# A change to a kernel

A Trainium2 kernel in raw Bass. Each change is traced through the code before it is run; then its result is given, and at the end why.

## The inputs

From the reference program:

~~~python
D_MODEL = 1024
BATCH = 1
SEQ = 512
DEPTH = 2
DEC_BATCH = 8
DEC_SEQ = 16
PAST_LEN = 128
CHUNK = 64
EPS = 1e-6
BRANCHES = 4
A_HEADS = 8
A_KV_HEADS = 2
A_GROUP = A_HEADS // A_KV_HEADS
A_HEAD_DIM = 64
WINDOW = 128
A_WIN_CHUNKS = WINDOW // CHUNK
A_SCALE = A_HEAD_DIM ** -0.5
N_BUCKETS = 32
MAX_DISTANCE = 128
POOL_WINDOWS = (2, 4, 8, 16)
POOL_GROUPS = 4
POOL_GROUP_DIM = 128
POOL_WIDTH = POOL_GROUPS * POOL_GROUP_DIM
POOL_HIST = max(POOL_WINDOWS) - 1
C_HEADS = 8
C_Q_RANK = 256
C_KV_RANK = 128
C_NOPE_DIM = 64
C_ROPE_DIM = 32
C_V_DIM = 64
C_SCALE = (C_NOPE_DIM + C_ROPE_DIM) ** -0.5
ROPE_BASE = 10000.0
Q_BLOCK = 128
CONV_WIDTH = 512
CONV_K = 31
D_FF = -(-8 * D_MODEL // (3 * 256)) * 256
IN_SIZES = (A_HEADS * A_HEAD_DIM, A_KV_HEADS * A_HEAD_DIM, A_KV_HEADS * A_HEAD_DIM, POOL_WIDTH,
            C_Q_RANK, C_KV_RANK, C_ROPE_DIM, 2 * CONV_WIDTH, BRANCHES * D_MODEL)
IN_COLS = sum(IN_SIZES)
kernel_name = 'hybrid_streaming_encoder_step'
~~~

The reference program's inputs, by name, type and shape:

~~~text
x_prompt: float32 [1, 512, 1024]
x_sample: float32 [8, 16, 1024]
cache_mla_ckv: float32 [2, 8, 128, 128]
cache_mla_kpe: float32 [2, 8, 128, 32]
cache_swa_k: float32 [2, 8, 128, 2, 64]
cache_swa_v: float32 [2, 8, 128, 2, 64]
state_pool: float32 [2, 8, 15, 512]
state_conv: float32 [2, 8, 30, 512]
norm_mix: float32 [2, 1024]
norm_ffn: float32 [2, 1024]
norm_final: float32 [1024]
w_in: float32 [2, 1024, 6816]
swa_sinks: float32 [2, 8]
rel_bias: float32 [32, 8]
w_o_a: float32 [2, 512, 1024]
w_pool: float32 [2, 4, 128, 128]
pool_scale: float32 [2, 512]
w_o_b: float32 [2, 512, 1024]
c_q_norm: float32 [2, 256]
w_uq: float32 [2, 256, 768]
c_kv_norm: float32 [2, 128]
w_uk: float32 [2, 128, 512]
w_uv: float32 [2, 128, 512]
w_o_c: float32 [2, 512, 1024]
conv_w: float32 [2, 31, 512]
conv_b: float32 [2, 512]
conv_ln_g: float32 [2, 512]
conv_ln_b: float32 [2, 512]
w_o_d: float32 [2, 512, 1024]
w_out: float32 [2, 1024, 1024]
w_ff_gate: float32 [2, 1024, 2816]
w_ff_up: float32 [2, 1024, 2816]
w_ff_down: float32 [2, 2816, 1024]
~~~

## The kernel

This version passes the check below. Parts that the changes do not touch are left out, as marked.

~~~python
import math
from contextlib import ExitStack
import concourse.bass as bass
import numpy as np
from concourse import mybir
F32 = mybir.dt.float32
F32R = mybir.dt.float32r
ACT = mybir.ActivationFunctionType
ALU = mybir.AluOpType
AX = mybir.AxisListType
P = 128
L = 2
# ... lines 13 to 96 left out
FF_FLOW = (("gate", 0), ("up", 0), ("gate", 1), ("up", 1), ("gate", 2), ("up", 2),
           ("gate", 3), ("downs", (0, 1, 2)), ("up", 3), ("gate", 4), ("up", 4), ("gate", 5), ("up", 5),
           ("gate", 6), ("downs", (3, 4, 5)), ("up", 6), ("gate", 7), ("up", 7), ("gate", 8), ("up", 8),
           ("gate", 9), ("downs", (6, 7, 8)), ("up", 9), ("gate", 10), ("up", 10), ("units", 18, 4))
# ... lines 101 to 103 left out
POOL_OPS = {"gate": (0, 3), "up": (0, 3), "down": (0, 3, 4, 6)}
class Operand:
    def __init__(self, load, start, cols, summed, pool, count, quad):
        self.load, self.start, self.cols, self.summed = load, start, cols, summed
# ... lines 108 to 111 left out
class Quad:
    def __init__(self, kind, n, index, nk, pair=None, out=None, pairs=None):
        self.kind, self.n, self.index, self.nk = kind, n, index, nk
        self.pair, self.out, self.pairs = pair, out, pairs
        self.g = 0
        self.before = self.after = None
def _ff_operands():
    ops, loads, quads, units = [], [], [], []
    pool = dve = 0
    def add(load, start, cols, by_pool, summed=None, quad=None):
# ... lines 122 to 128 left out
        ops.append(Operand(load, start, cols, summed, by_pool, pool if by_pool else dve, quad))
# ... lines 130 to 135 left out
    def quad(q):
        by_pool = range(RING) if q.g == 0 else POOL_OPS[q.kind]
# ... lines 138 to 140 left out
        for i, (load, start, summed) in enumerate(((a, 0, None), (a + 1, HW, F_SUM3), (a, 0, F_SUM2), (a + 1, 0, None),
                                                   (a, HW, F_SUM1), (a + 1, 0, F_SUM4), (a + 1, HW, None))):
            add(load, start, cols, i in by_pool, summed, q)
    q = d = 0
    last = None
    for step in FF_FLOW:
        new = []
        if step[0] in ("gate", "up"):
            new.append(Quad(step[0], len(ops), q, 4, pair=step[1]))
            q += 1
        elif step[0] == "downs":
            for i in range(KT // 2):
                new.append(Quad("down", len(ops) + 7 * i, d, len(step[1]), out=i, pairs=step[1]))
# ... lines 154 to 157 left out
        for v in new:
            v.g, v.before = len(quads), last
            if last is not None:
                last.after = v
# ... lines 162 to 164 left out
FF_OPS, FF_LOADS, FF_QUADS, FF_UNITS, N_POOL, N_DVE, N_PAIRED, N_DOWNS = _ff_operands()
N_QUADS, N_FF_UNITS = len(FF_QUADS), len(FF_UNITS)
GATE_UP = {(v.pair, v.kind): v for v in FF_QUADS if v.kind != "down"}
DOWNS = {(v.pairs, v.out): v for v in FF_QUADS if v.kind == "down"}
USES = FF_G0 + N_FF_UNITS // 2
N_FULL = sum(1 for a in FF_LOADS if a.tiles * a.halves == KT)
N_DOWN3 = sum(1 for a in FF_LOADS if a.halves == 2) - 2 * N_PAIRED
class Signal:
    def __init__(self, sem, per_layer, credit=0):
        self.sem, self.per, self.credit = sem, per_layer, credit
    def at(self, layer, k):
        return layer * self.per + (k + self.credit)
def encoder(nc, io):
    ctx = ExitStack()
    with ctx:
# ... lines 180 to 184 left out
        at = 0
        h_hi, at = sb("h_hi", [P, KT, T], F32R, at)
        h_lo, at = sb("h_lo", [P, KT, T], F32R, at)
# ... lines 188 to 202 left out
        x, at = sb("x", [P, KT, T], F32, at)
        ident, at = sb("ident", [P, P], F32, at)
        ones, at = sb("ones", [P, P], F32, at)
        dup, at = sb("dup", [64, P], F32, at)
        cs, at = sb("cos_sin", [P, T], F32, at)
        bias_p_at = at
        bias_p, at = sb("bias_prompt", [P, 4, P], F32, at)
        bias_s, at = sb("bias_sample", [P, SKEYS], F32, at)
        vec, at = sb("vec", [P, NVEC], F32, at)
        gfin, at = sb("gain_final", [P, KT], F32, at)
        gmix, at = sb("gain_mix", [P, L * KT], F32, at)
        pinv, at = sb("pool_first", [P, 4, 16], F32, at)
        eps, at = sb("eps", [P, 1], F32, at)
        unused, at = sb("unused", [P, 1], F32, at)
        rcol, at = sb("rstd_tokens", [P, T // P], F32, at)
        sg, at = sb("gate", [P, T], F32, at)
        t2a, at = sb("prod0", [P, T], F32, at)
        t2b, at = sb("prod1", [P, T], F32, at)
        t2 = [t2a, t2b]
        sq_at = at
        sq0, at = sb("square0", [P, T], F32, at)
        sq1, at = sb("square1", [P, T], F32, at)
        sq = [sq0, sq1]
        rstd_at = at
        rstd, at = sb("rstd", [P, T], F32, at)
        ff_at = at
        wuq, at = sb("w_uq", [P, 2, NH * P], F32, at)
        wuk, at = sb("w_uk", [P, NH, P], F32, at)
        wuv, at = sb("w_uv", [P, NH * 64], F32, at)
        wpl_at = at
        wpl, at = sb("w_pool", [P, 4, P], F32, at)
        kTs_at = at
        kTs, at = sb("k_sample", [P, NB, SKEYS], F32, at)
        Vs_at = at
        Vs, at = sb("v_sample", [SKEYS, NB, P], F32, at)
        ccT, at = sb("ckv_cache_t", [P, NB, PAST], F32, at)
        cct, at = sb("ckv_cache_tok", [P, NB, P], F32, at)
        kpc, at = sb("kpe_cache", [P, NB, PAST], F32, at)
        ntk, at = sb("ckv_new_tok", [P, NB, P], F32, at)
# ... lines 242 to 310 left out
        gb, fb = [sg, t2a], [t2b, sq1]
# ... lines 312 to 332 left out
        G = [ctx.enter_context(nc.psum_tensor(f"gemm{s}", [P, 2, 512], F32)) for s in range(2)]
# ... lines 334 to 430 left out
        gate_raw = signal("gate_scaled", N_PAIRED)
        gate_sum = signal("gate_sum_scaled", N_PAIRED)
# ... lines 433 to 478 left out
        def ff_operand(n):
            op = FF_OPS[n]
            if op.summed in (None, F_SUM1):
                src = raw[op.load % 4][:, op.start:op.start + op.cols]
            else:
                src = weight_sum(op.quad, op.summed)
# ... lines 485 to 510 left out
        def _(eng):
# ... lines 512 to 520 left out
            for l in range(L):
# ... lines 522 to 560 left out
                    for s in range(2):
                        unit(i * 2 + (A_UNITS + KT + s), s, layer_of(io["ws_proj"], l * M_PAIRS + i * 2 + s), 4 * P)
                def merge_units(first, last):
                    with eng.Fori(first, last) as i:
                        unit(i * 2 + A_UNITS, 0, layer_of(io["ws_gate"], l * M_PAIRS + i), UW)
                        unit(i * 2 + (A_UNITS + 1), 1, layer_of(io["ws_proj"], l * M_PAIRS + i), 4 * P)
                merge_units(KT, KT + 5)
                eng.wait_ge(o_split.sem, o_split.at(l, 8))
                eng.dma_start(wukt[:, :], one("w_ukt")).then_inc(wukt_loaded.sem, 16)
                merge_units(KT + 5, M_PAIRS)
                with eng.Fori(0, KT // 2) as i:
                    for s in range(2):
                        unit(i * 2 + (A_UNITS + 2 * M_PAIRS + s), s,
                             layer_of(io["ws_out"], l * KT + i * 2 + s), UW)
                full, down, last = l * N_FULL, l * N_DOWN3, l * KT
                for r, load in enumerate(FF_LOADS):
                    if r < 2:
                        eng.wait_ge(w_split.sem, w_split.at(l, 2 * UNITS - 2 + 2 * r))
                    elif r < 4:
                        eng.wait_ge(unit_done.sem, unit_done.at(l, UNITS - 1))
                    else:
                        eng.wait_ge(lo_pool.sem, lo_pool.at(l, FF_LOADS[r - 4].pool))
                        if FF_LOADS[r - 4].dve:
                            eng.wait_ge(lo_dve.sem, lo_dve.at(l, FF_LOADS[r - 4].dve))
                    width = load.tiles * load.halves * P
                    if width == UW:
                        dst, src, full = raw[r % 4][:, :], layer_of(io["ws_ff"], full), full + 1
                    elif load.halves == 2:
                        dst = raw[r % 4][:, :].rearrange("p (b c) -> p b c", b=2)[:, :, 0:load.tiles * P]
                        src = layer_of(io["ws_fq"], down).rearrange("p (b c) -> p b c", b=2)
                        down += 1
                    else:
                        dst, src, last = raw[r % 4][:, 0:width], layer_of(io["ws_fd"], last), last + 1
                    eng.dma_start(dst, src).then_inc(ff_loaded[r % 4].sem, 16)
            for out in (hist_out, kv_out, outs):
                eng.wait_ge(out.sem, out.at(L, 0))
            for s in range(2):
                eng.wait_ge(final_out[s], 16 * KT // 2)
        @block.gpsimd
        def _(eng):
            eng.sem_inc(w_split.sem, w_split.credit)
            eng.sem_inc(lo_pool.sem, lo_pool.credit)
            for l in range(L):
                def split(pair, s, width):
                    eng.wait_ge(w_loaded[s].sem, w_loaded[s].at(l, pair * 16 + 16))
                    for part, cols in enumerate(parts(width)):
                        done = unit_done if part else part_done
                        eng.wait_ge(done.sem, done.at(l, pair * 2 + (s - 1)))
                        eng.sem_inc(passed["pool"], 1)
                        eng.tensor_copy(w_hi[s][:, cols], w_raw[s][:, cols]).then_inc(w_high.sem, 1)
                        eng.wait_ge(w_high.sem, w_high.at(l, pair * 4 + (2 * s + part + 1)))
                        eng.tensor_tensor(w_lo[s][:, cols], w_raw[s][:, cols],
                                          w_hi[s][:, cols].bitcast(F32), ALU.subtract).then_inc(w_split.sem, 1)
                def pairs(first, count, w0, w1):
                    with eng.Fori(0, count) as i:
                        split(i + first, 0, w0)
                        split(i + first, 1, w1)
                pairs(0, A_UNITS // 2, UW, UW)
                pairs(A_UNITS // 2, KT // 2, UW, UW)
                pairs(A_UNITS // 2 + KT // 2, KT // 2, 4 * P, 4 * P)
                pairs(A_UNITS // 2 + KT, M_PAIRS - KT, UW, 4 * P)
                pairs(A_UNITS // 2 + M_PAIRS, KT // 2, UW, UW)
                def operand_low(n):
                    if n < len(FF_OPS) and FF_OPS[n].pool:
                        src, hi, lo = ff_operand(n)
                        eng.wait_ge(op_high.sem, op_high.at(l, n + 1))
                        eng.tensor_tensor(lo, src, hi.bitcast(F32), ALU.subtract).then_inc(lo_pool.sem, 1)
                lo_half, hi_half = halves[0][1], halves[1][1]
                def quad(v):
                    gate, pair = v.kind == "gate", v.pair
                    def value(k, t, cols):
                        eng.wait_ge(gate_act.sem, gate_act.at(l, 4 * pair + k))
                        eng.tensor_tensor(gb[t][:, cols], gb[t][:, cols], rstd[:, cols], ALU.mult)\
                           .then_inc(gate_done.sem, 1)
                    def summed(k, t):
                        eng.wait_ge(p_sum.sem, p_sum.at(l, 2 * v.index + k))
                        eng.tensor_tensor(gb[t][:, hi_half], gb[t][:, hi_half], rstd[:, hi_half], ALU.mult)\
                           .then_inc(gate_sum.sem, 1)
                    for i in range(5, 10):
                        operand_low(v.n + i)
# ... lines 641 to 649 stand in the diff
                        value(3, 0, hi_half)
                        value(4, 1, lo_half)
                for n in range(RING):
                    operand_low(n)
                for step in FF_FLOW:
                    if step[0] in ("gate", "up"):
                        quad(GATE_UP[step[1], step[0]])
                    elif step[0] == "downs":
                        for i in range(KT // 2):
                            quad(DOWNS[step[1], i])
                    else:
                        for n in range(FF_UNITS[0] + RING, len(FF_OPS)):
                            operand_low(n)
        @block.tensor
        def _(eng):
            eng.sem_inc(unit_done.sem, unit_done.credit)
            eng.sem_inc(part_done.sem, part_done.credit)
            eng.sem_inc(op_done.sem, op_done.credit)
            eng.wait_ge(first_loaded, 16 * 5)
            eng.matmul(B[7][0:NH, 0:RELW], relb[:, :], hot[:, :], start=True, stop=True).then_inc(rel_product, 1)
            eng.wait_ge(rel_copied, 1)
            def busy(n, bank=7):
                for _ in range(n):
                    eng.matmul(B[bank][:, 0:P], ones[:, :], ones[:, :], start=True, stop=True)
            busy(10, 6)
            def product(l, unit, dst, s, k, kk, hi, lo, first=True, last=True):
                if k in (0, CUT):
                    eng.wait_ge(w_split.sem, w_split.at(l, unit * 2 + (2 if k else 1)))
                wh, wl = w_hi[s][:, k * P:(k + 1) * P], w_lo[s][:, k * P:(k + 1) * P]
                for part, (w, r) in enumerate(((wh, hi), (wh, lo), (wl, hi))):
                    for hf, cols in halves:
                        mm = eng.matmul(dst[:, hf, 0:HALF], w, r[k][:, cols] if r in (xu_hi, xu_lo) else r[:, k, cols],
                                        start=first and k == 0 and part == 0,
                                        stop=last and k == kk - 1 and part == 2)
                if k == CUT - 1:
                    mm.then_inc(part_done.sem, 1)
                if k == kk - 1:
                    mm.then_inc(unit_done.sem, 1)
            def products(l, unit, dst, s, kk, hi, lo, first=True, last=True, ready=None):
                for k in range(kk):
                    if ready:
                        ready(k)
                    product(l, unit, dst, s, k, kk, hi, lo, first, last)
            def layer_norm_sum(l, a):
                eng.wait_ge(sq_added.sem, sq_added.at(l, a * (KT - 1)))
                bank = fill(l, ("nsum", a))
                for j in range(T // P):
                    mm = eng.matmul(bank[:, j:j + 1], ssum[:, j * P:(j + 1) * P], ones[:, 0:1], start=True, stop=True)
                mm.then_inc(side.sem, 1)
            def spread_factor(l, a):
                for g, first, last in spreads:
                    eng.wait_ge(spread_ready.sem, spread_ready.at(l, 2 * a + g + 1))
                    bank = fill(l, ("norm", a, g))
                    eng.matmul(bank[:, 0:(last - first) * P], ones[:, :], t2b[:, first * P:last * P],
                               start=True, stop=True).then_inc(side.sem, 1)
            def fill(l, name):
                _, bank, k = BANK[name]
                eng.wait_ge(b_free[bank].sem, b_free[bank].at(l, k))
                return B[bank]
            for l in range(L):
                def psum(s, use):
                    eng.wait_ge(g_free[s].sem, g_free[s].at(l, 2 * use))
                def h_tile(first):
                    return lambda k: eng.wait_ge(h_ready.sem, h_ready.at(l, first + k + 1))
                for u in range(RAW_UNITS[l]):
                    psum(u % 2, u // 2)
                    for k in range(KT):
                        if u == 0:
                            eng.wait_ge(xu_ready.sem, xu_ready.at(l, k + 1))
                            if l and k == KT // 2:
                                layer_norm_sum(l, 0)
                            if l and k == KT - 1:
                                spread_factor(l, 0)
                        elif l == 0 and u == 2 and k == 0:
                            layer_norm_sum(l, 0)
                        elif l == 0 and u == 2 and k == 3:
                            spread_factor(l, 0)
                        product(l, u, G[u % 2], u % 2, k, KT, xu_hi, xu_lo)
                for u in range(RAW_UNITS[l], 6):
                    psum(u % 2, u // 2)
# ... lines 730 to 1079 left out
                def block_product(v, i, dst, name, fresh):
                    tiles, wh, wl = weights(v.n + i)
                    for k in range(tiles):
                        if v.kind == "down":
# ... lines 1084 to 1095 left out
                def quad(v):
# ... lines 1097 to 1099 left out
                    elif b.kind == "gate":
                        eng.wait_ge(gate_raw.sem, gate_raw.at(l, 2 * b.pair + 1))
                    elif b.kind == "up":
# ... lines 1103 to 1111 left out
                    elif b.kind == "down":
                        eng.wait_ge(x_add.sem, x_add.at(l, 6 * b.index + 1))
                    elif b.kind == "up":
# ... lines 1115 to 1131 left out
                for step in FF_FLOW:
                    if step[0] in ("gate", "up"):
# ... lines 1134 to 1159 left out
        def _(eng):
# ... lines 1161 to 1210 left out
            for l in range(L):
# ... lines 1212 to 1454 left out
                    bank = filled(eng, l, ("Sv", b))
                    eng.activation(oTs[:, :, NQ * b:NQ * b + NQ], heads(bank[:, 0:P]), ACT.Copy)\
                       .then_inc(freed(("Sv", b)), 1)
                def prompt_high(t):
                    if t == 0:
                        evacuated(eng, l, ("Cv", NH - 2))
                        evacuated(eng, l, ("Cv", NH - 1))
                        eng.wait_ge(unit_done.sem, unit_done.at(l, A_UNITS + 2 * KT * BRANCH_C))
                    eng.activation(o_hi[:, t, 0:NP], cout[:, t, 0:NP], ACT.Copy).then_inc(latent_high.sem, 1)
                c_exp(4 * NH, ("Ss", 0), SK)
                for b in range(NB):
                    if b + 1 < NB:
                        c_exp(4 * NH + b + 1, ("Ss", b + 1), SK)
                    if 1 <= b <= 4:
                        prompt_high(b - 1)
                    bank = filled(eng, l, ("St", b))
                    eng.activation(PT[b % 2][:, 0:2 * P], bank[:, 0:2 * P], ACT.Copy).then_inc(freed(("St", b)), 1)
                    if b:
                        s_out(b - 1)
                s_out(NB - 1)
                bank = filled(eng, l, "Su")
                eng.activation(o_hi[:, :, NP:T], bank[:, :].rearrange("p (t q) -> p t q", t=4), ACT.Copy)\
                   .then_inc(latent_high.sem, 1)
                eng.wait_ge(outs.sem, outs.at(l, 16 * 4))
                for s in range(2):
                    with eng.Fori(4 * s, 4 * s + 4) as m:
                        merge_gate(m + 3 * KT)
                        eng.wait_ge(merged.sem, merged.at(l, m + (3 * KT + 1)))
                        eng.activation(m_hi[:, bass.ds(m, 1), :], macc[:, bass.ds(m, 1), :], ACT.Copy)\
                           .then_inc(hi_ready.sem, 1)
                    tiles = slice(4 * s, 4 * s + 4)
                    eng.wait_ge(h_ready.sem, h_ready.at(l, KT + 4 * s + 4))
                    eng.wait_ge(x_parked.sem, x_parked.at(l, 16))
                    eng.dma_start(x[:, tiles, :], io["x_park"][:, tiles, :]).then_inc(x_back[s].sem, 16)
                def x_added(k, p0):
                    eng.wait_ge(g_free[k % 2].sem, g_free[k % 2].at(l, 2 * (p0 + k // 2) + 2))
                def cast(n):
                    op = FF_OPS[n]
                    if n >= RING:
                        eng.wait_ge(op_done.sem, op_done.at(l, n - RING + 1))
                    if op.summed is None:
                        eng.wait_ge(ff_loaded[op.load % 4].sem, ff_loaded[op.load % 4].at(l, 16 * (op.load // 4 + 1)))
                    else:
                        eng.wait_ge(t_made.sem, t_made.at(l, 4 * op.quad.g + op.summed + 1))
                    src, hi, _ = ff_operand(n)
                    eng.activation(hi, src, ACT.Copy).then_inc(op_high.sem, 1)
                lo_half, hi_half = halves[0][1], halves[1][1]
                def copied(src, dst):
                    eng.activation(dst, src, ACT.Copy).then_inc(p_copy.sem, 1)
                def act_hi(k):
                    gain = vec[:, V_GFFN + k:V_GFFN + k + 1]
                    eng.activation(hu_hi[:, k, lo_half], x[:, k, lo_half], ACT.Copy, scale=gain).then_inc(s_high.sem, 1)
                    eng.wait_ge(s_made.sem, s_made.at(l, sum_count(S3, k)))
                    eng.activation(s_hi[S3][:, k, :], s_sum[S3][:, k, :], ACT.Copy, scale=gain).then_inc(s_high.sem, 1)
                def sum_hi(name, k):
                    eng.wait_ge(s_made.sem, s_made.at(l, sum_count(name, k - 4)))
                    eng.activation(s_hi[name][:, k - 4, :], s_sum[name][:, k - 4, :], ACT.Copy).then_inc(s_high.sem, 1)
                sqrt_table()
                for k in range(KT):
                    x_added(k, A_UNITS // 2 + M_PAIRS)
                    if k < 4:
                        square_x(l, 0, k)
                        act_hi(k)
                    else:
                        gain = vec[:, V_GFFN + k:V_GFFN + k + 1]
                        eng.activation(t2b[:, HALF * (k % 2):HALF * (k % 2) + HALF], x[:, k, hi_half], ACT.Copy,
                                       scale=gain).then_inc(a_gained.sem, 1)
                        eng.activation(hu_hi[:, k, :], x[:, k, :], ACT.Copy, scale=gain).then_inc(s_high.sem, 1)
                        if k == KT - 1:
                            eng.wait_ge(op_done.sem, op_done.at(l, FF_QUADS[0].n + 1))
                            copied(QX, QY)
                        sum_hi(S2, k)
                        square_x(l, 0, k)
                        sum_hi(S1, k)
                        sum_hi(S4, k)
                    if k == 6:
                        for n in range(RING - 1):
                            cast(n)
                    elif k == 7:
                        cast(RING - 1)
                eng.wait_ge(ln_scaled.sem, ln_scaled.at(l, 4))
                def silu_block(value):
                    eng.activation(value, value, ACT.Silu).then_inc(gate_act.sem, 1)
                def f_high(t, src, slot):
                    eng.wait_ge(ff_value.sem, ff_value.at(l, t + 1))
                    eng.activation(f_slot(slot)[0], src, ACT.Copy).then_inc(ff_high.sem, 1)
                def block_high_made(pair, name):
                    if name == A11:
                        eng.wait_ge(up_first.sem, up_first.at(l, pair + 1))
                        src = fb[0][:, lo_half]
                    elif name == A22:
                        eng.wait_ge(up_second.sem, up_second.at(l, pair + 1))
                        src = fb[1][:, hi_half]
                    elif name == A12:
                        eng.wait_ge(ff_value.sem, ff_value.at(l, 2 * pair + 2))
                        src = fb[1][:, lo_half]
                    else:
                        eng.wait_ge(block_sum.sem, block_sum.at(l, block_count(pair, name, SUMS)))
                        src = f_sum_value[pair, name][:, :]
                    eng.activation(f_hi[pair, name][:, :], src, ACT.Copy).then_inc(block_high.sem, 1)
                def quad(v):
                    n, b, gate = v.n, v.before, v.kind == "gate"
                    split = v.kind == "up" and v.pair in SPLIT_PAIRS
                    follows = b is not None and b.kind == "up" and b.pair in SPLIT_PAIRS
                    def done(i):
                        eng.wait_ge(op_done.sem, op_done.at(l, n + i + 1))
                    if b is not None:
# ... lines 1562 to 1567 stand in the diff
                    if b is not None and b.kind == "down":
                        eng.wait_ge(x_add.sem, x_add.at(l, 6 * b.index + 5))
                    elif b is not None and b.kind == "up":
                        eng.wait_ge(ff_value.sem, ff_value.at(l, 2 * b.pair + 1))
                    elif b is not None:
# ... lines 1573 to 1578 stand in the diff
                    elif b is not None and b.kind == "up":
                        eng.wait_ge(ff_value.sem, ff_value.at(l, 2 * b.pair + 2))
                    elif b is not None:
                        eng.wait_ge(gate_raw.sem, gate_raw.at(l, 2 * b.pair + 2))
                    copied(QY, QV)
                    copied(QY, u2)
                    cast(n + 7)
                    done(3)
                    if b is None:
                        factor_tokens(l, 1)
                    cast(n + 8)
                    if follows:
                        for name in (S3, S1, S2, S4):
                            block_high_made(b.pair, name)
                    done(4)
                    copied(QV, u4)
                    if b is None:
                        factor_spread(l, 1)
                    if gate:
                        eng.wait_ge(gate_raw.sem, gate_raw.at(l, 2 * v.pair + 1))
                        silu_block(gb[0][:, lo_half])
                    cast(n + 9)
                    if split:
                        block_high_made(v.pair, A11)
                    done(5)
                    cast(n + 10)
                    if gate:
                        eng.wait_ge(gate_sum.sem, gate_sum.at(l, 2 * v.pair + 1))
                        silu_block(gb[1][:, hi_half])
                    if split:
# ... lines 1609 to 1619 stand in the diff
                u = 0
                for step in FF_FLOW:
                    if step[0] in ("gate", "up"):
                        quad(GATE_UP[step[1], step[0]])
                        continue
                    if step[0] == "downs":
                        for i in range(KT // 2):
                            quad(DOWNS[step[1], i])
                        continue
                    for m in range(KT):
                        for part in range(2):
                            if FF_UNITS[u] + part + RING < len(FF_OPS):
                                cast(FF_UNITS[u] + part + RING)
                        x_added(m, USES - KT // 2)
                        square_x(l, 1, m)
                        if l + 1 < L:
                            x_high(l + 1, m)
                        u += 1
                sqrt_table()
            x_ready(L)
            eng.wait_ge(t_ready.sem, t_ready.at(L, 0))
            row_factor(L, 0)
            for k in range(KT):
                eng.wait_ge(final_t, k + 1)
                eng.dma_start(io["o_y"][k], x[:, k, :]).then_inc(final_out[k % 2], 16)
        @block.vector
        def _(eng):
            for s in range(2):
                eng.sem_inc(g_free[s].sem, 1)
            eng.sem_inc(t_ready.sem, 1)
            eng.sem_inc(h_ready.sem, 1)
            eng.sem_inc(lo_dve.sem, lo_dve.credit)
            eng.sem_inc(x_add.sem, x_add.credit)
            eng.memset(eps[:, :], EPS).then_inc(eps_set, 1)
            eng.wait_ge(rel_product, 1)
            eng.tensor_copy(relv[:, :], B[7][0:NH, 0:RELW]).then_inc(rel_copied, 1)
            def scaled(l, n, name):
                evacuated(eng, l, name(0))
                evacuated(eng, l, name(1))
                eng.reciprocal(rstd[:, :], rstd[:, :]).then_inc(rstd_ready.sem, 1)
                eng.wait_ge(rstd_ready.sem, rstd_ready.at(l, n + 1))
            def factor_spread(l, a):
                evacuated(eng, l, ("norm", a, 0))
                evacuated(eng, l, ("norm", a, 1))
            def row_factor(l, a):
                evacuated(eng, l, ("nsum", a))
                eng.reciprocal(rcol[:, :], rcol[:, :]).then_inc(rstd_ready.sem, 1)
                eng.wait_ge(rstd_ready.sem, rstd_ready.at(l, 4 * a + 1))
                for g, first, last in spreads:
                    n = last - first
                    eng.tensor_tensor(t2b[:, first * P:last * P].rearrange("p (j t) -> p j t", j=n),
                                      ident[:, :].unsqueeze(1).to_broadcast([P, n, P]),
                                      rcol[:, first:last].unsqueeze(2).to_broadcast([P, n, P]), ALU.mult)\
                       .then_inc(spread_ready.sem, 1)
                if a == 0:
                    factor_spread(l, a)
            def h_low(l, k):
                eng.wait_ge(hi_ready.sem, hi_ready.at(l, k + 1))
                eng.tensor_tensor(h_lo[:, k, :], t2[k % 2][:, :], h_hi[:, k, :].bitcast(F32), ALU.subtract)\
                   .then_inc(h_ready.sem, 1)
            def act_sums(l, k):
                def made(name):
                    eng.wait_ge(s_made.sem, s_made.at(l, sum_count(name, k - 4)))
                if k < 4:
                    eng.wait_ge(g_free[k % 2].sem, g_free[k % 2].at(l, 2 * (A_UNITS // 2 + M_PAIRS + k // 2) + 2))
                    eng.tensor_tensor(s_sum[S3][:, k, :], x[:, k, halves[1][1]], x[:, k, halves[0][1]],
                                      ALU.subtract).then_inc(s_made.sem, 1)
                    return
                gain, gain_k = (vec[:, V_GFFN + t:V_GFFN + t + 1] for t in (k - 4, k))
                s1, s2, s4 = (s_sum[name][:, k - 4, :] for name in (S1, S2, S4))
                eng.wait_ge(a_gained.sem, a_gained.at(l, k - 3))
                eng.scalar_tensor_tensor(s1, x[:, k - 4, halves[1][1]], gain, t2b[:, HALF * (k % 2):HALF * (k % 2) + HALF],
                                         ALU.mult, ALU.add).then_inc(s_made.sem, 1)
                made(S1)
                eng.scalar_tensor_tensor(s2, x[:, k - 4, halves[0][1]], gain, s1, ALU.mult, ALU.subtract)\
                   .then_inc(s_made.sem, 1)
                made(S2)
                eng.scalar_tensor_tensor(s4, x[:, k, halves[0][1]], gain_k, s2, ALU.mult, ALU.add)\
                   .then_inc(s_made.sem, 1)
            def act_low(l, k, name):
# ... lines 1700 to 1736 left out
            for l in range(L):
# ... lines 1738 to 1773 left out
                def glu(i):
# ... lines 1775 to 1792 left out
                    g, gate = G[1], gate1 if i == 1 else sg
                    eng.tensor_tensor(cvp[:, i, CH:CH + HALF], gate[:, 0:HALF], g[:, 0, 0:HALF], ALU.mult)\
                       .then_inc(g_free[1].sem, 1)
                    eng.tensor_tensor(cvp[:, i, CH + HALF:CH + NP], gate[:, HALF:NP], g[:, 1, 0:PT1], ALU.mult)
                    eng.tensor_tensor(cvs[:, i, :, CH:CH + NQ], heads(gate[:, NP:T]), heads(g[:, 1, PT1:HALF]), ALU.mult)\
# ... lines 1798 to 2065 left out
                def weight_sums(v, fourth):
# ... lines 2067 to 2070 left out
                    def made(k):
# ... lines 2072 to 2075 left out
                    if fourth:
                        made(2)
# ... lines 2078 to 2085 left out
                    made(1)
                    split_before(2)
                    eng.tensor_tensor(t2_, t3, b11, ALU.subtract).then_inc(t_made.sem, 1)
                    made(2)
# ... lines 2090 to 2117 left out
                lo_half, hi_half = halves[0][1], halves[1][1]
                def summed(src, other, dst):
                    eng.tensor_tensor(dst, src, other, ALU.add).then_inc(p_sum.sem, 1)
                def block_summed(pair, name):
                    value = f_sum_value[pair, name][:, :]
                    other = f_sum_value[pair, S1 if name == S2 else S2][:, :]
                    if name == S3:
                        eng.wait_ge(ff_value.sem, ff_value.at(l, 2 * pair + 1))
                        left, right, op = fb[0][:, hi_half], fb[0][:, lo_half], ALU.subtract
                    elif name == S1:
                        eng.wait_ge(up_second.sem, up_second.at(l, pair + 1))
                        left, right, op = fb[0][:, hi_half], fb[1][:, hi_half], ALU.add
                    elif name == S2:
                        eng.wait_ge(block_sum.sem, block_sum.at(l, block_count(pair, S1, SUMS)))
                        left, right, op = fb[0][:, lo_half], other, ALU.subtract
                    else:
                        eng.wait_ge(block_sum.sem, block_sum.at(l, block_count(pair, S2, SUMS)))
                        eng.wait_ge(ff_value.sem, ff_value.at(l, 2 * pair + 2))
                        left, right, op = fb[1][:, lo_half], other, ALU.add
                    eng.tensor_tensor(value, left, right, op).then_inc(block_sum.sem, 1)
                def block_low(pair, name):
                    src = {A11: fb[0][:, lo_half], A22: fb[1][:, hi_half], A12: fb[1][:, lo_half]}.get(name)
# ... lines 2140 to 2145 left out
                def next_sums(v, fourth):
                    if v.after is not None:
                        weight_sums(v.after, fourth)
                def next_low(v, n):
                    if v.after is not None:
                        operand_low(n)
                def quad(v):
                    n, q, pair, up, b = v.n, v.index, v.pair, v.kind == "up", v.before
                    split = up and pair in SPLIT_PAIRS
                    follows = b is not None and b.kind == "up" and b.pair in SPLIT_PAIRS
# ... lines 2156 to 2170 left out
                    if not up:
                        eng.tensor_tensor(gb[0][:, lo_half], rstd[:, lo_half], QX, ALU.mult).then_inc(gate_raw.sem, 1)
                    else:
# ... lines 2174 to 2176 left out
                        eng.tensor_tensor(fb[0][:, lo_half], gb[0][:, lo_half], QX, ALU.mult).then_inc(up_first.sem, 1)
# ... lines 2178 to 2181 left out
                    summed(corner(v), u4, QW if up else gb[1][:, hi_half])
                    if up:
                        gated(2)
                        eng.wait_ge(p_sum.sem, p_sum.at(l, 2 * q + 1))
                        eng.tensor_tensor(fb[1][:, hi_half], QW, gb[1][:, hi_half], ALU.mult).then_inc(up_second.sem, 1)
# ... lines 2187 to 2193 left out
                    summed(QZ, u2, QZ if up else gb[0][:, hi_half])
                    if up:
                        gated(3)
                        eng.wait_ge(p_sum.sem, p_sum.at(l, 2 * q + 2))
                        eng.tensor_tensor(fb[0][:, hi_half], QZ, gb[0][:, hi_half], ALU.mult).then_inc(ff_value.sem, 1)
                        done(6)
                        gated(4)
                        eng.tensor_tensor(fb[1][:, lo_half], gb[1][:, lo_half], QV, ALU.mult).then_inc(ff_value.sem, 1)
                    else:
                        done(6)
                        eng.tensor_tensor(gb[1][:, lo_half], rstd[:, lo_half], QV, ALU.mult).then_inc(gate_raw.sem, 1)
# ... lines 2205 to 2210 left out
                    elif up:
                        for t in range(2):
                            f_low(2 * pair + t, fb[t][:, :], 2 * pair + t - LAST_TILE)
                def down_quad(v):
# ... lines 2215 to 2225 left out
                    added(QW, m + 1, hi_half)
                    copied(4)
                    added(u2, m, hi_half)
                    done(3)
                    added(QX, m, lo_half)
# ... lines 2231 to 2233 left out
                    added(u4, m + 1, hi_half)
# ... lines 2235 to 2237 left out
                    added(QZ, m, hi_half)
                    next_low(v, n + 11)
                    done(6)
                    added(QV, m + 1, lo_half)
# ... lines 2242 to 2247 left out
                for step in FF_FLOW:
                    if step[0] in ("gate", "up"):
# ... lines 2250 to 2287 left out
def lay_out(d):
# ... lines 2289 to 2298 left out
    qa, ka, va, ub, cq, ckv, kpe, ud, gate = (w[:, :, a:b] for a, b in (
# ... lines 2300 to 2317 left out
    for step in FF_FLOW:
        if step[0] in ("gate", "up"):
            w_t = gate_t if step[0] == "gate" else up_t
# ... lines 2321 to 2343 left out
    out = {
        "x": xs.reshape(T, KT, P).transpose(2, 1, 0),
        "ws_in": np.stack([u[n] for n in UNIT_ORDER], 1).reshape(L * A_UNITS, P, UW),
        "ws_gate": cat([tiles(gate[:, :, DM * g:DM * g + DM]) for g in order], 1).reshape(L * M_PAIRS, P, UW),
# ... lines 2348 to 2374 left out
def kernel(**inputs):
# ... lines 2376 to 2379 left out
    io = {k: nc.dram_tensor(f"in_{k}", v.shape, F32, kind="ExternalInput").ap() for k, v in arrays.items()}
    for k, shape in OUTPUTS.items():
        io[k] = nc.dram_tensor(k, shape, F32, kind="ExternalOutput").ap()
    io["rel_scr"] = nc.dram_tensor("rel_scr", (NH, CHUNK, RELW), F32, kind="Internal").ap()
    io["x_park"] = nc.dram_tensor("x_park", (P, KT, T), F32, kind="Internal").ap()
# ... lines 2385 to 2399 left out
~~~

## The check

Each version is built for the chip and then run in the instruction-level simulator with its race detector on. The run must end, and the outputs must be finite and agree with the reference within bounds. A version can fail by a data race, a semaphore race, a deadlock, NaN or inf, wrong values, a read of memory that it has not written, or a refusal by the build. The simulator fills memory that was never written with NaN and refuses most reads of bytes that still belong to an earlier tile. The race detector takes semaphore waits and drains, with what follows from them, as order. Queue order serves between TensorE's matmuls and transposes, except in the row-tile case below; on another engine it does not order a compute instruction's write after an earlier compute instruction's read, whatever the distance. It also counts as data races, when nothing orders them, two engines on one PSUM bank and 32-partition quadrant, reads included; two matmuls from different row tiles of one tiling mode into one bank and quadrant; and two Pool instructions in which different Q7 cores both read or both write the same 16 partitions, the cores being counted from each operand's start partition. A wait on an engine's compute instruction covers its earlier compute instructions. Most reads of SBUF or PSUM bytes last written under another tensor's name are refused, padding included.

## Change 1, to the kernel above

~~~diff
--- before.py
+++ after.py
@@ -641,9 +641,9 @@
                     if gate:
                         value(1, 0, lo_half)
                         summed(1, 1)
+                        summed(2, 0)
                     operand_low(v.n + 10)
                     if gate:
-                        summed(2, 0)
                         value(2, 1, hi_half)
                     operand_low(v.n + 11)
                     if gate:
@@ -1562,6 +1562,9 @@
                         done(0)
                         copied(QX, QY)
                     cast(n + 5)
+                    if v.kind == "up":
+                        eng.wait_ge(gate_sum.sem, gate_sum.at(l, 2 * v.pair + 2))
+                        silu_block(gb[0][:, hi_half])
                     if follows:
                         block_high_made(b.pair, A12)
                     done(1)
@@ -1573,6 +1576,9 @@
                         eng.wait_ge(p_sum.sem, p_sum.at(l, 2 * b.index + 2))
                     copied(corner(v), QZ)
                     cast(n + 6)
+                    if v.kind == "up":
+                        eng.wait_ge(gate_raw.sem, gate_raw.at(l, 2 * v.pair + 2))
+                        silu_block(gb[1][:, lo_half])
                     done(2)
                     if b is not None and b.kind == "down":
                         eng.wait_ge(x_add.sem, x_add.at(l, 6 * b.index + 6))
@@ -1609,11 +1615,6 @@
                         block_high_made(v.pair, A22)
                     done(6)
                     cast(n + 11)
-                    if gate:
-                        eng.wait_ge(gate_sum.sem, gate_sum.at(l, 2 * v.pair + 2))
-                        silu_block(gb[0][:, hi_half])
-                        eng.wait_ge(gate_raw.sem, gate_raw.at(l, 2 * v.pair + 2))
-                        silu_block(gb[1][:, lo_half])
                     if v.kind == "up" and not split:
                         for t in range(2):
                             f_high(2 * v.pair + t, fb[t][:, :], 2 * v.pair + t - LAST_TILE)
~~~

### Trace

1. The hunks in order.
   - Pool `quad`: `summed(2, 0)` (waits `p_sum`, writes `gb[0]` hi, increments `gate_sum`) moves above `operand_low(v.n + 10)`.
   - Scalar `quad`, after `cast(n + 5)`: an up quad waits `gate_sum` 2·pair+2 and runs Silu on `gb[0]` hi, incrementing `gate_act`.
   - Scalar, after `cast(n + 6)`: an up quad waits `gate_raw` 2·pair+2 and runs Silu on `gb[1]` lo, incrementing `gate_act`.
   - Scalar, after `cast(n + 11)`: the same two waits and Silus leave the gate quad.

2. Does moving `summed(2, 0)` up make a cycle? It waits `p_sum.at(l, 2 * v.index + 2)`, raised by Vector in the same gate quad at `summed(QZ, u2, QZ if up else gb[0][:, hi_half])`. The Pool work now behind it is operand n+10, which is operand 3 of the next quad (seven operands per quad). The gate's own operands run n to n+6, and their Pool shares, 0 and 3, were made earlier. The gate's products do not need the delayed item. Some Vector lines between are left out; the printed ones show no cycle here.

3. Are the moved Silus legal and ordered? Operands are SBUF fp32 `gb` halves, in place, on ScalarE, as before. `gb[0]` hi is written by Vector, scaled by Pool, and then Silu waits `gate_sum`. `gb[1]` lo is written by Vector with `gate_raw`, the second count of the pair, and Silu waits 2·pair+2. Each read is covered by its own wait. `gate_act` still rises in the order 1, 2, 3, 4 within a pair: blocks 1 and 2 in the gate quad, 3 and 4 in the up quad.

4. Who consumes counts 3 and 4? Pool's gate quad still ends with `value(3, 0, hi_half)` and `value(4, 1, lo_half)`, each starting with `eng.wait_ge(gate_act.sem, gate_act.at(l, 4 * pair + k))`. Pool therefore stands at the end of gate quad p until Scalar has reached up quad p.

5. First trip, pair 0: the flow is gate 0, up 0. Before `value(3)` Pool has made lows through gate.n+11, which is up.n+4. `RING` is inferred as 5, from the ranges 5 to 11 and the ring start. Scalar in up 0 needs operands 0 and 1 of up to be done for its `done(0)`, `cast(n + 5)`, `done(1)`, `cast(n + 6)`. Pool's shares of up are 0 and 3, both made. Vector needs only `gated(1)` at that stage, from Silu 1 of the gate quad. Scalar can reach both Silus and Pool resumes. Pairs 1 and 2 are the same shape.

6. Middle trip, pair 3: does an up quad always follow its gate? `FF_FLOW` reads `("gate", 3), ("downs", (0, 1, 2)), ("up", 3)`. KT is 1024/128 = 8, so KT // 2 = 4 down quads, 28 operands, lie between. Pool walks the same flow: it calls `quad(GATE_UP[3, "gate"])` and only after that returns reaches the downs.

7. In gate 3 Pool makes lows through gate.n+11, which is down0.n+4, then `value(3)` waits `gate_act` 4·3+3 = 15. At that point 3 full pairs give 12 and gate 3 gives two more: 14. Count 15 comes from Scalar inside up 3, after four down quads in its own queue.

8. Can Scalar cross the four downs with Pool stopped? `POOL_OPS["down"]` is (0, 3, 4, 6), so down0.n+6 is a Pool low. It comes from `operand_low(v.n + 6)` in the range(5, 10) loop of Pool's down0 quad, which Pool has not entered. Scalar in down0 has `done(6)`, a wait for `op_done` past operand n+6. TensorE's wait for the low operand is in left-out lines, so a second, printed route is followed.

9. The loader waits `lo_pool.at(l, FF_LOADS[r - 4].pool)` before refilling a raw slot. With `lo_pool` frozen, loads four past those of down0 are never issued. Scalar's `cast` of their unsummed operands waits `ff_loaded` inside the remaining downs. So Scalar cannot reach up 3 even by that route.

10. The cycle is closed: Pool at `value(3)` needs `gate_act` 15; Scalar, the only source, is behind the downs; the downs need Pool's later lows. No other increment of `gate_act` is printed. Pairs 6 and 9 have the same interleaving.

11. Weighing: steps 2, 3 and 5 leave no race or wrong read among the printed lines, and pairs 0 to 2 go through. The stall at gate 3 of layer 0 is fixed by queue order, so it is met on every schedule and before any output exists. The forecast is a deadlock.

Verdict before the run: it deadlocks (chance of passing: 3 in 100).

### Result

The version deadlocked.

~~~text
DeadlockException: Deadlock detected!
simulate(): machine quiescent with 18 timeline(s) still parked — deadlock:
  core 0 I-1529: parked on SemWait { wait: SyncWait { sync_type: semaphore, id: 210, ant_name: Some("gate_silu"), wait_mode: sem_ge_imm, wait_value: Some(15), wait_reg: None }, receive_overhead_ns: 35 }
  core 0 I-17873: parked on SemWait { wait: SyncWait { sync_type: semaphore, id: 204, ant_name: Some("operand_multiplied"), wait_mode: sem_ge_imm, wait_value: Some(57), wait_reg: None }, receive_overhead_ns: 4 }
  core 0 I-23403: parked on SemWait { wait: SyncWait { sync_type: semaphore, id: 204, ant_name: Some("operand_multiplied"), wait_mode: sem_ge_imm, wait_value: Some(57), wait_reg: None }, receive_overhead_ns: 7 }
[cut]
~~~

## Trying a fix

Steps 7 to 10 found it: "gate_silu" 15 is Pool's `value(3, 0, hi_half)` in gate 3, ahead of the downs; the two "operand_multiplied" 57 waits likely belong to down0. Pool's third and fourth `value` calls must follow their Silus into the up quad.

~~~diff
--- before.py
+++ after.py
@@ -637,4 +637,7 @@
                         eng.tensor_tensor(gb[t][:, hi_half], gb[t][:, hi_half], rstd[:, hi_half], ALU.mult)\
                            .then_inc(gate_sum.sem, 1)
+                    if v.kind == "up":
+                        value(3, 0, hi_half)
+                        value(4, 1, lo_half)
                     for i in range(5, 10):
                         operand_low(v.n + i)
@@ -647,7 +650,4 @@
                         value(2, 1, hi_half)
                     operand_low(v.n + 11)
-                    if gate:
-                        value(3, 0, hi_half)
-                        value(4, 1, lo_half)
                 for n in range(RING):
                     operand_low(n)
~~~

For adjacent pairs Pool's order is unchanged, and the run passed pairs 0 to 2 with it. For pairs 3, 6 and 9 Pool now serves the downs first, and the last down makes its lows through up.n+4 before `value(3)`. Scalar's two Silus need no later Pool low. The `gb` halves stay live across the downs as before. A left-out Vector wait on `gate_done` inside the downs is the remaining, small risk. Chance of passing: 88 in 100.

The patched version passed the check.

The run confirms that gate 3 and the later pairs no longer stall; the patched version was not run on a chip. It cures the fault and keeps both Silus in the up quad. "must follow" is too strong: before the change both sides stood in the gate quad. For pairs 3, 6 and 9 Pool's last two scalings no longer precede the downs. Assigning the two 57 waits to down0 guesses at left-out lines.

## Why change 1 failed

The deciding rule comes from the code: an in-order stream must not wait for an increment that its producer issues only behind work that still needs that stream. Before the change Scalar issued all four Silus of a pair in the gate quad, where Pool waited for them, so no down quad lay between wait and increment.

A chip would hang too: the Trainium skill calls the ScalarE and GpSimd queues strict FIFO and names unsatisfiable semaphore waits as a cause of hangs (not run).

The trace in hindsight. The forecast was right. Steps 6 to 8 decided it: the downs between gate 3 and up 3, the count 15 and operand 6 of the first down quad.

Step 2 is false for the first quad: "their Pool shares, 0 and 3" ignores `range(RING) if q.g == 0`, which gives 0 to 4 with step 5's inferred `RING`; all are made by the opening loop, so nothing changes.

Step 9 rests on left-out lines: how `FF_LOADS[...].pool` is set is not printed. Since operand 4 of that down quad was made, the stop of every load four past is not shown.

Step 11's "before any output exists" is not shown and is doubtful: in each layer Scalar waits `outs.at(l, 16 * 4)` before the feed-forward, so some stores seem to be finished by then. The deadlock does not depend on it. TensorE's wait for the low part is left out; the run's stop of `operand_multiplied` supports it.

The patched version bears this out: with Pool's two waits moved behind the downs, the stall is gone.

To carry over. When a produced signal is moved from one scheduled block to a later one, walk the schedule for every place where other blocks come between, and check whether the waiting engine owes those blocks, or the part of the later block ahead of the signal, work that it issues only after its wait.
